# Two-layer gated attention trunk: differential attention, then low-rank latent attention

A Trainium2 kernel in Tile, and a series of changes to it. Each change is traced through the code, then its result is given.

The kernel runs two attention layers over 1024 tokens of width 1024, with float32 products built by `mm3` from three matmuls on split high and low parts. In layer 0, `attn0` walks eight query tiles per head: `q_tile` computes scores and the softmax, and a `Tail` object later transposes the probabilities and multiplies them by V. The list `tails` holds the two newest tiles, so a tile's second transpose falls two tiles after its scores, while `hooks`, `side` and `stream0` interleave deferred work. During head 7, `extra0` opens the pools of the output projection, loads weights through `todo`, and lets `pre0` begin products that `out_proj` completes. PSUM banks are handed out by `bank`; data dependences and slot releases order the engines, and many results that cross a phase go through DRAM tiles such as `oS`.

## The inputs

The reference program's inputs, by name, type and shape:

~~~text
x: float32 [1, 1024, 1024]
c: float32 [1, 1024]
positions: int32 [1, 1024]
ada_w0: float32 [1024, 3072]
ada_b0: float32 [3072]
norm_g0: float32 [1024]
w_in0: float32 [1024, 4096]
lam_q1: float32 [64]
lam_k1: float32 [64]
lam_q2: float32 [64]
lam_k2: float32 [64]
subln_g: float32 [128]
w_out0: float32 [1024, 1024]
ada_w1: float32 [1024, 3072]
ada_b1: float32 [3072]
norm_g1: float32 [1024]
w_in1: float32 [1024, 1728]
q_a_norm_g: float32 [384]
w_q_b: float32 [384, 1536]
kv_a_norm_g: float32 [256]
w_kv_b: float32 [256, 2048]
w_out1: float32 [1024, 1024]
final_norm_g: float32 [1024]
~~~

## The kernel

This version passes the check below. Parts that the changes do not touch are left out, as marked.

~~~python
import math
from contextlib import ExitStack, nullcontext
import numpy as np
import concourse.bass as bass
import concourse.tile as tile
from concourse import mybir
from concourse._compat import with_exitstack
from concourse.masks import make_identity
F32 = mybir.dt.float32
F32R = mybir.dt.float32r
I32 = mybir.dt.int32
BF16 = mybir.dt.bfloat16
AF = mybir.ActivationFunctionType
ALU = mybir.AluOpType
AX = mybir.AxisListType
PSUM = bass.MemoryType.PSUM
DRAM = bass.MemoryType.DRAM
P = 128
D = 1024
T = 1024
NT = T // P
KT = D // P
HF = 512
NH = 8
QL = 384
KVL = 256
EPS = 1e-6
_W = [("norm_g0", KT), ("ada_bsh0", KT), ("ada_bsc0", KT), ("norm_g1", KT), ("ada_bsh1", KT),
      ("ada_bsc1", KT), ("subln_g", 1), ("q_a_norm_g", 3), ("kv_a_norm_g", 2), ("inv", 1), ("ada_bg0", KT), ("ada_bg1", KT)]
VEC, NVEC = {}, 0
# ... lines 31 to 33 left out
DEF = 7
ROT = 3
# ... lines 36 to 39 left out
Z_PRE = 16
V_LATE = 6
MODS = (2, 1, 1, 1, 0, 0, 0, 0)
V1_AT = (3, 2)
NORM_AT = 4
PRE0 = (0, 0, 0, 0, 0, 0, 1, 1, 1, 2, 1)
PRE1 = (0, 0, 0, 0, 0, 0, 0, 1, 1, 1, 1)
OW0 = (3, 4)
OP0 = (6, 4)
LAST1 = (((0, 1), 0, HF), ((2,), 0, HF), ((3,), 0, 256), ((3,), 256, HF))
Z_LAST = 4
FILL7 = ((0, 1, 1, 1, 1, 0),) * 4
G_WAIT = 3
G1_AT = 7
VB = (3, 3)
WV1 = 3
ADA_B = 4
X1_AT = 6
HL_V = (0, 1)
SKEW1 = 3
X_ACT0 = (0, 2)
X_CUT = 256
WARM = (8, 9)
SIN_AT = (4, 5, 7)
FIN_LAG = 1
SKEW = 1
PADL = 96 // 4
PADR = 96 // 4
GUARD = 2.0 ** 40
FMAX = 3.4028e38
# ... lines 70 to 72 left out
def f32v(ap):
    return ap.bitcast(F32)
@with_exitstack
def trunk(ctx: ExitStack, tc: tile.TileContext, A, out):
    nc = tc.nc
    SP, PE, V, S, G = nc.sync, nc.tensor, nc.vector, nc.scalar, nc.gpsimd
    def pool(stack, name, bufs=1, side="left", space=None):
        kw = dict(name=name, bufs=bufs, reuse_waits="tile")
        if space is not None:
            kw["space"] = space
            if space == DRAM:
# ... lines 84 to 86 left out
        return stack.enter_context(tc.tile_pool(**kw))
# ... lines 88 to 90 left out
    padl.tile([P, PADL], F32, name="padl")
    pst = ExitStack()
    ps = None
    NB = {}
# ... lines 95 to 103 left out
    def bank(tag, name, shape=None):
        nonlocal turn
        if tag == "acc":
            turn += 1
            if (turn - 1) % (2 + NB.get("accx", 0)) < 2:
                return psa.tile([P, HF], F32, name=name, tag="acc", bufs=2)
            tag = "accx"
        return ps.tile(shape or [P, HF], F32, name=name, tag=tag, bufs=NB[tag])
    dr = pool(ctx, "dr", bufs=1, space=DRAM)
    padr = pool(ctx, "padr", side="right")
    padr.tile([P, PADR], F32, name="padr")
    wst = pool(ctx, "wst", side="right")
    vS = [[dr.tile([4, 2, P, 2, 4, P], F32, name=f"vS{l}_{f}") for f in range(2)] for l in range(2)]
    oS = dr.tile([NH, 2, 2, P, HF], F32, name="oS")
    oF = dr.tile([NH, 2, P, HF], F32, name="oF")
    tS = dr.tile([7, 4, P, HF], F32, name="tS")
    sS = dr.tile([4, 2, P, HF], F32, name="sS")
    x1S = dr.tile([NT, P, D], F32, name="x1S")
    zS = dr.tile([NH, 2, P, HF], F32, name="zS")
    gateS = [dr.tile([D], F32, name=f"gateS{l}") for l in range(2)]
    ident = const.tile([P, P], F32, name="ident")
    make_identity(nc, ident)
    ones = const.tile([P, P], F32, name="ones")
    V.memset(ones, 1.0)
    cosT = const.tile([P, T], F32, name="cosT")
    sinT = const.tile([P, T], F32, name="sinT")
    vec = const.tile([P, NVEC], F32, name="vec")
    SP.dma_start(vec, A["vec"])
    def part(name):
        lo, n = VEC[name]
        return vec[:, lo : lo + n]
    mods = []
    for l in range(2):
        a_ = const.tile([P, KT], F32, name=f"moda{l}")
        b_ = const.tile([P, KT], F32, name=f"modb{l}")
        mods.append((part(f"norm_g{l}"), part(f"ada_bsh{l}"), part(f"ada_bsc{l}"), a_, b_))
    g8 = const.tile([P, 1], F32, name="g8")
    V.tensor_scalar(g8, part("subln_g"), 0.5 * (1.0 - LAM0) * math.sqrt(P) / GUARD, None, op0=ALU.mult)
    qag, kvg, inv = part("q_a_norm_g"), part("kv_a_norm_g"), part("inv")
    neglam = const.tile([P, 1], F32, name="neglam")
    mhalf = const.tile([P, 4], F32, name="mhalf")
    V.memset(mhalf, -0.5)
    def rsqrt(w, n):
        y = sm.tile([P, n], F32, name="rq_y")
        G.tensor_tensor(out=y, in0=w, in1=mhalf[:, :n], op=ALU.pow)
        return y
    def rsqrt8k(w):
        y, u = sm.tile([P, 1], F32, name="rq_y"), sm.tile([P, 1], F32, name="rq_t")
# ... lines 152 to 156 left out
    def mm3(psum, ah, al, bh, bl, first, last, skip=False):
        PE.matmul(psum, ah, bh, start=first, stop=False, skip_group_check=skip)
        PE.matmul(psum, ah, bl, start=False, stop=False, skip_group_check=skip)
        mm3.last = PE.matmul(psum, al, bh, start=False, stop=last, skip_group_check=skip).ins
    mk = {}
    def behind(eng):
        return tc.issue_after(mk[eng]) if eng in mk else nullcontext()
    def in_turn(ins):
        return tc.keep_in_program_order(ins) if mk else ins
    def load_strip(srcs, nks, wp=None, pair_of=None):
        return split_strip(fetch_strip(srcs, nks), wp, pair_of)
    def fetch_strip(srcs, nks):
        raws = []
        for src, nk in zip(srcs, nks):
            raw = wst.tile([P, HF], F32, name="wraw", tag="wraw", bufs=2)
# ... lines 172 to 181 left out
    def split_raw(raw, nk, wp=None, pair_of=None):
# ... lines 183 to 186 left out
        else:
            h_ = (wp or wst).tile([P, HF], F32R, name="wh", tag="whl", bufs=4 if wp else 6)
            l_ = (wp or wst).tile([P, HF], F32R, name="wl", tag="whl", bufs=4 if wp else 6)
# ... lines 190 to 199 left out
    def strip_half(w, rhs, half):
        hi, lo = w
        acc = bank("acc", "acc")
        n = len(hi)
        for k in range(n):
# ... lines 205 to 207 left out
    def gen_half(w, rhs, half, consume):
        hi, lo = w
        n = len(hi)
        for k in range(n):
            if k == 0:
                acc = bank("acc", "acc")
            rh, rl = rhs[k][half]
            mm3(acc, hi[k], lo[k], rh, rl, k == 0, k == n - 1)
# ... lines 216 to 218 left out
    def gen_strips(items, ready):
        n = len(ready)
        raws = items[n][0]()
        for i, (_, rhs, consume) in enumerate(items):
            w = ready[i] if i < n else nxt
            nxt = ([], [])
            at = [0, 5][: len(raws)] if i >= n - 1 else []
            for half in range(2):
                for k, _ in enumerate(gen_half(w, rhs, half, lambda acc, half=half, consume=consume: consume(acc, half))):
                    if half == 1 and k in at:
                        for a, b in zip(nxt, split_raw(*raws.pop(0))):
                            a += b
                        if not raws and i + 2 < len(items):
                            raws = items[i + 2][0]()
                            at = at[: at.index(k) + 1]
                    yield
    class Side:
        def __init__(self):
            self.q = []
        def add(self, *entries):
            self.q += entries
# ... lines 240 to 244 left out
        def flush(self):
            while self.q:
                self.tick()
    side = Side()
    class Stream:
        def __init__(self, gen):
            self.gen = gen
            self.count = 0
        def step(self, n):
            for _ in range(n):
                if next(self.gen, self) is self:
                    return
                self.count += 1
                side.tick()
    def rope(rp, acc, half, scale, eng=G):
        cs = slice(half * HF, half * HF + HF)
        raw = rp.tile([P, HF], F32, name="rp_raw", tag="rp", bufs=6)
        sw = rp.tile([P, HF], F32, name="rp_sw", tag="rp", bufs=6)
        r = rp.tile([P, HF], F32, name="rp_r", tag="rp", bufs=6)
        if scale == 1.0:
            S.copy(raw, acc)
        else:
            S.mul(raw, acc, scale)
        for q in range(4):
            SP.dma_start(sw[q * 32 : q * 32 + 32], raw[(q ^ 1) * 32 : (q ^ 1) * 32 + 32])
        r_ = eng.tensor_mul(r, raw, cosT[:, cs])
        if eng is G:
            in_turn(r_)
        def rot():
            in_turn(G.tensor_mul(sw, sw, sinT[:, cs]))
        def fin():
            with behind("V"):
                V.tensor_add(r, r, sw)
            return r
# ... lines 279 to 294 left out
    def store_v(l, sp, acc, tt, fh, tag="vst", bufs=None):
        v = sp.tile([P, 2, HF], F32R, name="v_hl", tag=tag, bufs=bufs or VB[l])
# ... lines 297 to 303 left out
    def load_v(vp, l, h):
        vt = []
        for th in range(2):
            t = vp.tile([P, 2, 4, P], F32R, name="vt", tag="vt", bufs=3)
# ... lines 308 to 310 left out
    def transpose_p(p, pth, ptl, t, kh):
        tr = bank("tr", "tr", [P, 4, P])
        for j in range(4):
            kt = kh * 4 + j
            PE.transpose(tr[:, j, :], p[:, kt * P : (kt + 1) * P], ident)
        dst = slice(t * P, (t + 1) * P)
        mk["S"] = S.copy(pth[kh][:, :, dst], tr).ins
        mk["V"] = V.tensor_sub(ptl[kh][:, :, dst], tr, f32v(pth[kh][:, :, dst])).ins
    def pv(o_, vt, pth, ptl, kh):
        for j in range(4):
            mm3(o_, vt[kh][:, 0, j, :], vt[kh][:, 1, j, :], pth[kh][:, j, :], ptl[kh][:, j, :], kh + j == 0, kh * 4 + j == NT - 1)
    def alloc_pt(ap_):
        pth = [ap_.tile([P, 4, 2 * P], F32R, name="pth", tag="pt", bufs=6) for _ in range(2)]
        ptl = [ap_.tile([P, 4, 2 * P], F32R, name="ptl", tag="pt", bufs=6) for _ in range(2)]
        return pth, ptl
    def softmax_part(ap_, s_ps, zs, bufs=3):
        nm = sm.tile([P, 1], F32, name="nm")
        mk["V"] = V.reduce_max(nm, s_ps, axis=AX.X, negate=True).ins
        e = ap_.tile([P, T], F32, name="e", tag="e", bufs=bufs) if ap_ else s_ps
        mk["S"] = S.activation(e, s_ps, AF.Exp, bias=nm, scale=1.0, accum_out=zs).ins
        return e
    def bcast_rows(sp, y, tag, bufs):
        d_ = dr.tile([HF], F32, name="bc_d", tag="bcd", bufs=4)
        SP.dma_start(d_.rearrange("(p t) -> p t", p=P), y)
        b = sp.tile([P, HF], F32, name="bc_s", tag=tag, bufs=bufs)
        SP.dma_start(b, d_[None, :].to_broadcast([P, HF]))
        return b, b.rearrange("p (q t) -> p t q", t=4)
    def t3(ap_):
        return ap_.rearrange("p (t q) -> p t q", t=4)
    def mod_load(src, mp, nb, tag="ada"):
        w = mp.tile([P, D], F32, name="ada", tag=tag, bufs=nb)
        mod_load.last = SP.dma_start(w, src).ins
        return w
    def mod_dot(w, bias, acc, c_):
        return V.tensor_tensor_reduce(out=w, in0=w, in1=c_, scale=0.5, scalar=bias, op0=ALU.mult, op1=ALU.add, accum_out=acc)
# ... lines 346 to 359 left out
    def inv_rms(ss, n):
        V.tensor_scalar(ss, ss, 1.0 / D, EPS, op0=ALU.mult, op1=ALU.add)
        return rsqrt(ss, n)
# ... lines 363 to 370 left out
    def h_chunk(l, xn4, k, dst, hp, sub=G, wide=False, act=False, f32=None):
# ... lines 372 to 382 left out
        tmp = f32.rearrange("p (j q) -> p j q", j=4) if f32 is not None else hp.tile([P, n, P], F32, name="h32", tag="h32", bufs=2)
# ... lines 384 to 391 left out
    h0 = [[(Hp.tile([P, HF], F32R, name=f"h0h{k}_{f}"), Hp.tile([P, HF], F32R, name=f"h0l{k}_{f}")) for f in range(2)] for k in range(KT)]
# ... lines 393 to 400 left out
    def load_x(half, j):
        if half == 1 and j > 1:
            x_ = [wp.tile([P, HF], F32, name="xth", tag="rp", bufs=6) for _ in range(2)]
        else:
            x_ = [p1.tile([P, D], F32, name="xt", tag="xt", bufs=6)]
# ... lines 406 to 409 left out
    def sq_piece(piece, dst, on_act):
        n = piece.shape[1]
        if on_act:
            junk = p1.tile([P, D], BF16, name="junk", tag="junk", bufs=1)
            return S.activation(junk[:, :n], piece, AF.Square, accum_out=dst)
        junk = p1.tile([P, D], BF16, name="junk2", tag="h32", bufs=2)
        return V.tensor_tensor_reduce(out=junk[:, :n], in0=piece, in1=piece, scale=1.0, scalar=0.0, op0=ALU.mult, op1=ALU.add, accum_out=dst)
    def sq_halves(pieces, dst):
        other = sm.tile([P, 1], F32, name="xs2")
# ... lines 419 to 421 left out
    def fetch_wv(src):
        raw = p1b.tile([P, HF], F32, name="wvr", tag="wvr", bufs=2)
        SP.dma_start(raw, src)
        return raw
    def load_wv(src, eng=G):
        return split_wv(fetch_wv(src), eng)
    def split_wv(raw, eng=G):
        h_ = p1b.tile([P, HF], F32R, name="wvh", tag="wv", bufs=16)
        l_ = p1b.tile([P, HF], F32R, name="wvl", tag="wv", bufs=16)
# ... lines 431 to 435 left out
    def keep_busy(n):
        for _ in range(n):
            PE.matmul(warm[:, 0:P], ones, ones, start=True, stop=True)
    crow = p1.tile([P, D], F32, name="crow", tag="ada", bufs=ADA_B)
    th = p1.tile([P, D], F32, name="cth", tag="ada", bufs=ADA_B)
# ... lines 441 to 444 left out
    def ada0(j, i):
        return mod_load(A["ada_ss0"][j, i], p1, ADA_B)
    wm0 = [ada0(0, i) for i in range(2)]
    posi = p1.tile([P, 256], I32, name="posi", tag="rot", bufs=3)
    ang = p1.tile([P, 256], F32, name="ang", tag="rot", bufs=3)
    kk = p1.tile([P, 256], F32, name="kk", tag="rot", bufs=3)
    def angles():
# ... lines 452 to 454 left out
        MAGIC = float(1.5 * 2 ** 23)
# ... lines 456 to 458 left out
        PI = float(np.float32(3.1415925))
# ... lines 460 to 470 left out
    c_last = V.scalar_tensor_tensor(out=crow[0:1, :], in0=th[0:1, :], scalar=1.0, in1=crow[0:1, :], op0=ALU.add, op1=ALU.mult).ins
    cb = bank("cb", "cb", [P, D])
    for f in range(2):
        fs = slice(f * HF, f * HF + HF)
# ... lines 475 to 477 left out
    c2 = pg.tile([P, D], F32, name="c2")
    y0 = [None] * 4
    ss0 = sm.tile([P, 4], F32, name="xss")
# ... lines 481 to 484 left out
    for j in range(3):
        y0[j] = y_[:, j : j + 1]
        S.mul(xs0[j][0][:, :X_CUT], xs0[j][0][:, :X_CUT], y0[j])
    sq_halves([xs0[3][0][:, :HF], xs0[3][0][:, HF:]], ss0[:, 3:4])
    y0[3] = inv_rms(ss0[:, 3:4], 1)[:, 0:1]
    h_chunk.act = S.mul(xs0[3][0][:, :X_CUT], xs0[3][0][:, :X_CUT], y0[3]).ins
    def x_rest(j):
        V.tensor_scalar(xs0[j][0][:, X_CUT:], xs0[j][0][:, X_CUT:], y0[j], None, op0=ALU.mult)
    tabS = [dr.tile([4, 32, 256], F32, name=f"tabS{i}") for i in range(3)]
    nsin = p1.tile([P, 256], F32, name="nsin", tag="rot", bufs=3)
# ... lines 495 to 509 left out
    def load_tables():
        for g in range(4):
            for d_, s_ in ((cosT, tabS[0]), (sinT, tabS[1 + g % 2])):
                SP.dma_start(d_[g * 32 : g * 32 + 32].rearrange("p (b t) -> p b t", b=4), s_.rearrange("b p t -> p b t"))
    vacc = [bank("acc", "vacc") for _ in range(4)]
    kacc = bank("acc", "kacc")
    wv0, wk0 = [], [[], []]
    def ada_pair():
        t = p1.tile([P, 2, HF], F32R, name="wq0", tag="ada", bufs=ADA_B)
        return t[:, 0, :], t[:, 1, :]
# ... lines 520 to 580 left out
    ssa, ssb = [sm.tile([P, 2], F32, name="xss") for _ in range(2)]
# ... lines 582 to 584 left out
    with tc.issue_after(h_chunk.act):
        for j in range(2):
            sx = sm.tile([P, 1], F32, name="xs2")
# ... lines 588 to 592 left out
    for j in range(2):
        V.tensor_scalar(xs1[2 + j][0], xs1[2 + j][0], yb[:, j : j + 1], None, op0=ALU.mult)
        S.mul(xs1[2 + j][1], xs1[2 + j][1], yb[:, j : j + 1])
    load_tables()
    qacc = strip_half(wq0, h0, 0)
    q_mm = mm3.last
    for tt in range(4):
        store_v(0, p1b, vacc[tt], tt, 0)
    vacc = [bank("acc", "vacc") for _ in range(4)]
    for k in range(KT + SKEW1):
        if k < KT:
# ... lines 604 to 615 left out
    def v0_tile(tt, fh, wv):
        half, tl = tt // 4, tt % 4
        acc = bank("acc", "vps")
        c_ = slice(tl * P, (tl + 1) * P)
        for k in range(KT):
# ... lines 621 to 626 left out
    KS, QS, GZ = {}, {}, {}
    def k_done(h):
        def f(acc, half):
            rot, fin = rope(wp, acc, half, 1.0, G if h else V)
            def g():
                t = a0a.tile([P, 2, HF], F32R, name="ks", tag="ks", bufs=4)
                stack_k(t, fin())
                KS.setdefault(h, [None, None])[half] = t
            side.add(*[None] * ROT, rot, *[None] * (DEF - 1 - ROT), g)
        return f
    def q_done(h):
        def f(acc, half):
            rot, fin = rope(wp, acc, half, SC0, G if h else V)
            def g():
                qa = a0a.tile([P, 2, HF], F32R, name="qa", tag="qs", bufs=4)
                qb = a0a.tile([P, 2, HF], F32R, name="qb", tag="qs", bufs=4)
# ... lines 643 to 646 left out
    def silu_gate(tp, acc):
        th = tp.tile([P, HF], F32, name="zth", tag="rp", bufs=6)
        gz = wst.tile([P, HF], F32, name="gz", tag="gz", bufs=3)
# ... lines 650 to 652 left out
    def z_done(h):
        def f(acc, half):
            GZ.setdefault(h, [None, None])[half] = silu_gate(wp, acc)
        return f
    def strip0(kind, h):
        return lambda: fetch_strip([A["w_s0"][kind, h, f] for f in range(2)], [4, 4])
# ... lines 659 to 683 left out
    lam4 = p1b.tile([P, 4, 64], F32, name="lam4", tag="lam", bufs=1)
    with tc.issue_after(mod_load.last):
        SP.dma_start(lam4, A["lam"].to_broadcast([P, 4, 64]))
    lp = sm.tile([P, 2], F32, name="lp")
# ... lines 688 to 699 left out
    def q_tile(h, half, ti, zz, ep, mid=lambda i: None):
        ql = slice(ti * P, (ti + 1) * P)
        zs = [zz[:, ti : ti + 1], sm.tile([P, 1], F32, name="z1")]
        es = []
        qa, qb = QS[h][half]
        for c in range(2):
            s_ps = bank("sc", "s", [P, T])
            for src, fst in ((qa, True), (qb, False)):
                for kc in range(2):
                    PE.matmul(s_ps[:, kc * HF : (kc + 1) * HF], src[:, c, ql], KS[h][kc][:, c, :], start=fst, stop=not fst)
            with tc.issue_after(combined[-1]) if c == 0 and combined else nullcontext():
                es.append(softmax_part(None if c else ep, s_ps, zs[c], 1 if ep is a0a else 3))
            mid(c)
        e0, e1 = es
# ... lines 714 to 719 left out
    for tt in range(8):
        if tt == V_LATE:
            psum("ps2", sc=2, tr=1, pv=1)
            zz0 = sm.tile([P, 4], F32, name="zz")
            first += [zz0, q_tile(0, 0, 0, zz0, a0a)]
# ... lines 725 to 734 left out
    def finish(o, y, l, h, half, dst, ap_, dgs):
        if dst is None:
            b, rb = bcast_rows(ap_, y, "osq", 4)
            def scale():
                in_turn(G.tensor_mul(t3(o), t3(o), rb))
                hooks.append(split)
            def split():
# ... lines 742 to 748 left out
                SP.dma_start(oS[h, half, 1], o)
            if l == 0 and (h, half) >= (NH - 2, 1):
                hooks.append(lambda: hooks.append(scale))
            else:
                hooks.append(scale)
            return
        rb = bank("z" if l else "m", "rb")
        for j in range(4):
            js = slice(j * P, (j + 1) * P)
            V.tensor_scalar(dgs[:, js], ident, y[:, j : j + 1], None, op0=ALU.mult)
            PE.matmul(rb[:, js], ones, dgs[:, js], start=True, stop=True)
        V.tensor_mul(o, o, rb)
        if l == 1:
            return
        hi, lo = dst
        S.copy(hi, o)
        V.tensor_sub(lo, o, f32v(hi))
    def head_out(o_, o, sq):
        S.activation(sq, o_, AF.Square, scale=1.0 / GUARD)
        S.mul(o, o_, g8[:, 0:1])
    def subln(o, sq, zz, half, h, dst):
        if dst is None:
            in_turn(G.tensor_mul(o, o, GZ[h][half]))
        else:
            V.tensor_mul(o, o, GZ[h][half])
        def rest():
            pt = bank("acc" if dst is None else "tr", "ssq")
            for j in range(4):
                PE.matmul(pt[:, j : j + 1], sq[:, j * P : (j + 1) * P], ones[:, 0:1], start=True, stop=True)
            w = sm.tile([P, 4], F32, name="sl_w")
            fin = sm.tile([P, 4], F32, name="sl_f")
            V.tensor_mul(fin, zz, zz)
            V.scalar_tensor_tensor(out=w, in0=fin, scalar=P * EPS / GUARD ** 2, in1=pt[:, 0:4], op0=ALU.mult, op1=ALU.add)
            V.scalar_tensor_tensor(out=fin, in0=fin, scalar=FMAX / GUARD ** 2, in1=w, op0=ALU.mult, op1=ALU.is_ge)
            V.tensor_scalar(w, w, 3.0e38, None, op0=ALU.min)
            y = rsqrt(w, 4)
            in_turn(G.tensor_mul(y, y, fin))
            finish(o, y, 0, h, half, dst, a0b if dst is None else None, sq)
        if dst is None and h < NH - 1:
            hooks.append(rest)
        else:
            rest()
    class Tail:
        def __init__(self, qp, t, e, zz, c):
            self.qp, self.t, self.e, self.zz, self.c = qp, t, e, zz, c
            self.mate = tails[1]
        def turn(self, kh):
            if kh == 0:
                self.pt = alloc_pt(self.c["pool"]) if self.t == 0 else self.mate.pt
                self.mate = None
            transpose_p(self.e, *self.pt, self.t, kh)
        def pv(self, kh):
            c, qp = self.c, self.qp
            if self.t == 0:
                return
            if kh == 0:
                if qp == 0:
                    c["vt"] = load_v(c["pool"], c["l"], c["h"])
                if qp % 2 == 0:
                    c["o_"] = bank("pv", "pv")
                    c["open"](qp // 2)
            cs = slice((qp % 2) * 256, (qp % 2) * 256 + 256)
            pv(c["o_"][:, cs], c["vt"], *self.pt, kh)
            if kh == 1 and qp % 2 == 1:
                c["close"](qp // 2, c["o_"], self.zz)
    tails, hooks = [None, None], []
# ... lines 815 to 842 left out
    def attn0(h, fills, extra=None, late=None):
        def close(half, o_, zz):
            if late and half == 1:
                ctx_["late"] = late(o_, zz)
                return
            o = a0b.tile([P, HF], F32, name="o", tag="o", bufs=2)
            sq = a0b.tile([P, HF], F32, name="osq", tag="osq", bufs=4)
            head_out(o_, o, sq)
            subln(o, sq, zz, half, h, None)
        ctx_ = dict(pool=a0b, l=0, h=h, open=lambda half: None, close=close)
        for qp in range(4):
            half = qp // 2
            if qp % 2 == 0:
                zz = first.pop(0) if first else sm.tile([P, 4], F32, name="zz")
            for t in range(2):
                fl = fills(qp * 2 + t)
                def fill(i):
                    if fl[i]:
                        stream0.step(fl[i])
                def mid(c):
                    if c == 0:
                        fill(0)
                        if tails[0]:
                            tails[0].turn(1)
                        fill(1)
                if first:
                    e0 = first.pop()
                else:
                    e0 = q_tile(h, half, (qp * 2 + t) % 4, zz, a0b, mid)
                    fill(2)
                    after_scores(fill, 3)
                side.tick()
                tails[:] = [tails[1], Tail(qp, t, e0, zz, ctx_)]
                if extra:
                    extra(qp * 2 + t)
        if late:
            run_tails(lambda i: extra(8 + i))
            while hooks:
                hooks.pop(0)()
            return ctx_["late"]
    def gate_steps0():
        gcol = sm.tile([P, KT], F32, name="gcol", tag="gcol", bufs=1)
        yield
        w = []
        for j in range(KT):
# ... lines 888 to 890 left out
            for _ in range(5):
                yield
            js = slice(j, j + 1)
            with behind("V"):
                mod_dot(w.pop(0), part("ada_bg0")[:, js], gcol[:, js], c2)
        SP.dma_start(gateS[0].rearrange("(p j) -> p j", p=P), gcol)
    gate0 = gate_steps0()
    for h in range(NH - 1):
        attn0(h, lambda i: FILL0[i], lambda i: next(gate0, None))
    assert next(gate0, 0) == 0
    def load_ot(dst, src):
        for part_, src_ in zip(dst, src):
            SP.dma_start(f32v(part_), src_)
    class OutW:
        def __init__(self, l, pre, npre, nraw):
            self.l, self.pre, self.npre, self.nraw, self.late, self.nlate = l, pre, npre, nraw, None, 0
            self.gb = pre.tile([P, D], F32, name="gb", tag="gb", bufs=1)
            SP.dma_start(self.gb, gateS[l][None, :].to_broadcast([P, D]))
        def fetch(self, f, h):
            raw = self.pre.tile([P, HF], F32, name="wor", tag="wor", bufs=self.nraw)
            SP.dma_start(raw, A[f"w_out{self.l}"][f, h])
            return raw
        def load(self, f, h, spare=False):
            return self.split(self.fetch(f, h), h, spare)
        def split(self, raw, h, spare=False):
# ... lines 916 to 920 left out
            hi = wpool.tile([P, HF], F32R, name="woh", tag=tag, bufs=nb)
            lo = wpool.tile([P, HF], F32R, name="wol", tag=tag, bufs=nb)
# ... lines 923 to 925 left out
            return hi, lo
    def mm_o(acc, OT, W, h, gi, i, n=slice(0, HF)):
        oh, ol = OT[h][gi]
        c_ = slice(i * P, (i + 1) * P)
        mm3(acc[:, n], oh[:, c_], ol[:, c_], W[h][0][:, n], W[h][1][:, n], h == 0, h == NH - 1)
    class Pre:
        def __init__(self, OT, W0):
            self.OT, self.W0, self.accs, self.n = OT, W0, [], 0
        def step(self):
            if not self.accs:
                self.accs = [bank("acc", "oacc") for _ in range(2)]
            for i in range(2):
                mm_o(self.accs[i], self.OT, self.W0, self.n, 0, i)
            self.n += 1
    def out_proj(OT, ow, W0, pre, wpool, xpool, nlate, nx, xsrc, tile_done, group_done):
        nonlocal turn
        ow.late, ow.nlate = wpool, nlate
        for gi in range(2):
            fulls = []
            for i in range(4):
                full = xpool.tile([P, D], F32, name="xfull", tag="xfull", bufs=nx)
                SP.dma_start(full, xsrc[gi * 4 + i])
                fulls.append(full)
            for f in range(2):
                fs = slice(f * HF, (f + 1) * HF)
                first = gi == f == 0
                accs = list(pre.accs) if first else []
                if first:
                    turn = len(accs)
                accs += [bank("acc", "oacc") for _ in range(4 - len(accs))]
                W = []
                for h in range(NH):
                    W.append(W0[h] if first and h < len(W0) else ow.load(f, h))
                for h in range(NH):
                    for i in range(2 if first and h < pre.n else 0, 4):
                        mm_o(accs[i], OT, W, h, gi, i)
                    side.tick()
                for i in range(4):
                    y = wpool.tile([P, HF], F32, name="oy", tag="oy", bufs=2)
                    V.tensor_mul(y, accs[i], ow.gb[:, fs])
                    V.tensor_add(fulls[i][:, fs], fulls[i][:, fs], y)
                    if f:
                        tile_done(gi * 4 + i, fulls[i])
            group_done(gi, fulls)
    stX, stO = ExitStack(), ExitStack()
    xp = None
    def xt2k(name):
        return xp.tile([P, HF], F32R, name=name, tag="x", bufs=16)
    def pair(pl, name):
        return pl.tile([P, HF], F32R, name=name + "h"), pl.tile([P, HF], F32R, name=name + "l")
    def extra0(i):
        nonlocal xp, ow
        if i < Z_LAST:
            return
        if i == Z_LAST:
# ... lines 981 to 984 left out
            xp = pool(stX, "xp", side="right")
            OT.extend([(xt2k("oth0"), xt2k("otl0")), None] for _ in range(NH))
            op = pool(stO, "OT0", side="right")
            for h in EARLY:
                OT[h][1] = pair(op, f"ot{h}_")
            o7.append(op.tile([P, HF], F32, name="o7"))
            o7.append(op.tile([P, HF], F32, name="sq7"))
            pw = pool(stO, "pw0", side="right")
            ow = OutW(0, pw, *OW0)
            ot = [lambda h=h: load_ot(OT[h][0], [oS[h, 0, i] for i in range(2)]) for h in range(NH - 1)]
            todo.extend(pre_plan(ot, ow, OW0[0], W0))
        for _ in range(-(-len(todo) // max(1, 7 - i))):
            todo.pop(0)()
        for _ in range(PRE0[i]):
            pre0.step()
    def pre_plan(ot, ow, npre, W0):
        plan, raws = [], []
        for h in range(len(ot) + 2):
# ... lines 1003 to 1006 left out
            if 2 <= h < npre + 5:
                plan.append(lambda h=h - 2: W0.append(ow.split(raws[h], h, h >= npre)))
        return plan
    EARLY = (0, 1, 2, NH - 1)
    OT, W0, o7, todo, ow = [], [], [], [], None
    pre0 = Pre(OT, W0)
    def late0(o_, zz):
        o, sq = o7
        head_out(o_, o, sq)
        return lambda: subln(o, sq, zz, 1, NH - 1, OT[NH - 1][1])
    tail0 = attn0(NH - 1, lambda i: FILL7[i] if i < Z_LAST else (0,) * 6, extra0, late0)
    mk.clear()
    load_ot(OT[NH - 1][0], [oS[NH - 1, 0, i] for i in range(2)])
    st2b.close()
    st2a.close()
    stG.close()
    kpp = pool(ctx, "kpp")
    KP = [kpp.tile([P, HF], F32R, name=f"kps{f}") for f in range(2)]
    psum("ps3", accx=3, tr=2, m=1)
    sth = ExitStack()
    h1p = pool(sth, "h1")
# ... lines 1028 to 1032 left out
    for h in range(3, NH - 1):
        OT[h][1] = pair(p3, f"ot{h}_")
    ss1 = [sm.tile([P, 4], F32, name="ss1") for _ in range(2)]
    def done0(tt, full):
        SP.dma_start(x1S[tt], full)
        junk = p3.tile([P, D], BF16, name="tjunk", tag="tjunk", bufs=1)
        S.activation(junk, full, AF.Square, accum_out=ss1[tt // 4][:, tt % 4 : tt % 4 + 1])
    w4, h1f, lm = [], {}, {}
    def strip1(i, wpool=None):
        return load_strip([A["w_s1"][i, f] for f in range(2)], [4, 4], wpool)
    def group0(gi, fulls):
# ... lines 1044 to 1053 left out
        if gi == 0:
            side.add(lambda: w4.append(strip1(0)), None, lambda: w4.append(strip1(1, h1p)))
    ot = [lambda h=h: load_ot(OT[h][1], [oS[h, 1, i] for i in range(2)]) for h in range(NH - 1)]
    side.add(None, None, *ot[:3], tail0, *ot[3:])
    out_proj(OT, ow, W0, pre0, p3, p3x, *OP0, [A["x"][tt] for tt in range(NT)], done0, group0)
    st3.close()
    stO.close()
    stC = ExitStack()
    up = pool(stC, "u", side="right")
    def ut(name, spare=False, dt=F32R):
        return up.tile([P, HF], dt, name=name, tag="us" if spare else "u", bufs=4 if spare else 20)
    TC = {}
    cS = dr.tile([5, 2, 2, P, HF], F32, name="cS")
# ... lines 1067 to 1071 left out
    def rpt(name, dt=F32):
        return wp.tile([P, HF], dt, name=name, tag="rp", bufs=6)
# ... lines 1074 to 1083 left out
    def h1q(q, half):
        return [h1[4 * q + k][half] for k in range(4)]
    def tmp4(name):
        return p4.tile([P, HF], F32, name=name, tag="zraw", bufs=6)
    def stage(eng):
        return tc.issue_after(lm[eng])
    def combos():
        t1d, t2d = [None] * 4, [None] * 4
        for n, d_ in ((2, t2d), (1, t1d)):
            for k in range(4):
                d_[k] = [ut(f"t{n}{x_}", n == 1 and k > 1) for x_ in "hl"]
        todo_ = []
        def split_t():
# ... lines 1097 to 1103 left out
        def step(n, k, x, y, dst, y2=None, x2=None):
            t = tmp4(f"t{n}f")
            with stage("V"):
                V.tensor_sub(t, x, y)
                if y2 is not None:
                    V.tensor_sub(t, t, y2)
                if x2 is not None:
                    V.tensor_add(t, t, x2)
            if todo_:
                split_t()
            todo_.append((n, k, t, dst))
            return t
        def t4d(k):
            pl, tag = (p4, "t4") if k < 2 else (h1p, "whl")
            return [pl.tile([P, HF], F32R, name="t4" + x_, tag=tag, bufs=4) for x_ in "hl"]
# ... lines 1119 to 1132 left out
    def run_norms():
        for f in norms[:]:
            norms.remove(f)
            f()
# ... lines 1137 to 1141 left out
    def lora(idx, dst, gvec, width, ws=None, first=None):
# ... lines 1143 to 1145 left out
        def put(i, half, acc):
            t = rpt("craw") if dst and i == 0 else lr.tile([P, HF], F32, name="craw", tag="craw", bufs=7)
            S.copy(t, acc)
            craw[i][half] = t
            if i == 0:
                sums[half] = lr.tile([P, HF], F32, name="csum", tag="csum", bufs=2)
# ... lines 1152 to 1156 left out
        def norm(half):
            pt = bank("tr", "cps", [P, 4, P])
            for j in range(4):
                PE.matmul(pt[:, 0, j : j + 1], sums[half][:, j * P : (j + 1) * P], ones[:, 0:1], start=True, stop=True)
            wv = sm.tile([P, 4], F32, name="c_w")
            V.tensor_scalar(wv, pt[:, 0, 0:4], 1.0 / width, EPS, op0=ALU.mult, op1=ALU.add)
            y = rsqrt(wv, 4)
            _, rb = bcast_rows(wp, y, "rp", 6)
            def rest():
                for i in range(n):
                    t = craw[i][half]
                    tc.keep_in_program_order(V.scalar_tensor_tensor(
                        out=t3(t), in0=t3(t), scalar=gvec[:, i : i + 1], in1=rb, op0=ALU.mult, op1=ALU.mult))
                norms.append(split)
            def split():
                for i in range(n):
                    t = craw[i][half]
                    hi = p4.tile([P, HF], F32R, name="c_h", tag="zraw", bufs=6)
# ... lines 1175 to 1179 left out
        for i, si in enumerate(idx):
            w = strip1(si) if i or ws is None else ws
            for half in range(2):
                if (i, half) == (0, 0) and first:
                    first(lambda acc: put(0, 0, acc))
                else:
# ... lines 1186 to 1188 left out
    def first_halves(put):
# ... lines 1190 to 1198 left out
        for _ in range(17):
            side.add(None, None, lambda: next(cg), None, None)
        accs = []
        for _ in gen_half(w4[0], h1, 1, accs.append):
            side.tick()
        kp_half(1, accs[0])()
    p4 = None
    lora((1, 2, 3), 0, qag, QL, w4[1], first_halves)
    zraw = []
    def z_fetch(p, parts):
        for m, f in parts:
            raw = p4.tile([P, HF], F32, name="zraw", tag="zraw", bufs=6)
# ... lines 1211 to 1213 left out
    for h in range(2):
        w = strip1(6 + h)
        for half in range(2):
            def put(acc, half=half):
                SP.dma_start(zS[h, half], silu_gate(wp, acc))
            half_and_norm(w, half, put)
            if h and not half:
                side.flush()
                z_fetch(1, ((0, 0), (0, 1), (1, 0), (1, 1)))
# ... lines 1223 to 1226 left out
    def z_weights():
        for _ in range(1, NH // 2):
# ... lines 1229 to 1233 left out
            s1 = p4.tile([P, HF], F32, name="zs1", tag="zraw", bufs=6)
# ... lines 1235 to 1240 left out
    def gate_out(h, half, c_, dst):
        th = wst.tile([P, HF], F32, name="zth", tag="gz", bufs=3)
# ... lines 1243 to 1247 left out
    def product(rhs):
        hi, lo = zq.pop(0)
        zq.append(next(zw, None))
        acc = bank("acc", "zacc")
        for k in range(4):
            mm3(acc, hi[k], lo[k], *rhs[k], k == 0, k == 3)
        return acc
# ... lines 1255 to 1283 left out
    def load_wk(fh):
        for k in range(2):
            raw = wst.tile([P, HF], F32, name="wvr", tag="wraw", bufs=2)
            SP.dma_start(raw, A["w_v1"][k, fh])
            h_, l_ = [pv1.tile([P, HF], F32R, name="wv" + x_, tag="wv1", bufs=4) if fh else ut("wv" + x_, True) for x_ in "hl"]
# ... lines 1289 to 1291 left out
    def v1_tile(tt, fh, sp, *buf):
        acc = bank("acc", "vps")
        c_ = slice((tt % 4) * P, (tt % 4 + 1) * P)
        for k in range(2):
# ... lines 1296 to 1298 left out
    CK, CQ = [[None, None] for _ in range(2)], [[None, None] for _ in range(3)]
# ... lines 1300 to 1305 left out
    def late_z(i):
        if i == 0:
            load_ck(CK, 3, [(k, half) for half in range(2) for k in range(2)])
            for name, nk in (("w_qr", 3), ("w_kn", 2), ("w_qn", 3)):
                raw = p4.tile([P, HF], F32, name="zraw", tag="zraw", bufs=6)
# ... lines 1311 to 1328 left out
    gcol1 = sm.tile([P, KT], F32, name="gcol", tag="gcol", bufs=1)
    def gate_steps():
# ... lines 1331 to 1356 left out
        for h in range(4):
            (b11, b12), (b21, b22) = b_ = [[ap3.tile([P, HF], F32, name="ob", tag="ob", bufs=nob) for _ in range(2)] for _ in range(2)]
# ... lines 1359 to 1368 left out
            t2 = ap3.tile([P, HF], F32, name="ot2", tag="ob", bufs=nob)
# ... lines 1370 to 1383 left out
    def pair_steps(h):
        a = [ap3.tile([P, HF], F32, name="oa", tag="ob", bufs=nob) for _ in range(4)]
# ... lines 1386 to 1418 left out
    def qp_done(h):
        def f(acc, half):
            rot, fin = rope(wp, acc, half, SC1)
            def g():
                qa = ap.tile([P, 2, HF], F32R, name="qpa", tag="qps", bufs=4)
                qb = ap.tile([P, 2, HF], F32R, name="qpb", tag="qps", bufs=4)
# ... lines 1425 to 1432 left out
    def strip_l1(name, i, nk):
        return lambda: fetch_strip([A[name][i]], [nk])
# ... lines 1435 to 1461 left out
    def attn1(h, fills, extra=None, late=None):
        def open_(half):
            ctx_["gz"] = wst.tile([P, HF], F32, name="gz1", tag="gz", bufs=3)
            SP.dma_start(ctx_["gz"], zS[h, half])
        def close(half, o_, zz):
            if late and half == 1:
                ctx_["late"] = late(o_, zz, ctx_["gz"])
                return
            o = ap2.tile([P, HF], F32, name="o1", tag="o", bufs=2)
            V.scalar_tensor_tensor(out=o, in0=o_, scalar=0.5, in1=ctx_["gz"], op0=ALU.mult, op1=ALU.mult)
            V.reciprocal(zz, zz)
            finish(o, zz, 1, h, half, None, ap2, None)
        ctx_ = dict(pool=ap, l=1, h=h, open=open_, close=close)
        for qp in range(4):
            half = qp // 2
            if qp % 2 == 0:
                zz = first1.pop(0) if first1 else sm.tile([P, 4], F32, name="zz1")
# ... lines 1479 to 1481 left out
                def fill(i):
                    if fl[i]:
                        stream1.step(fl[i])
# ... lines 1485 to 1507 left out
    zz0 = sm.tile([P, 4], F32, name="zz1")
# ... lines 1509 to 1526 left out
    class Seven:
        def __init__(self):
            self.raws, self.A, self.W = {}, {}, {}
            self.kept = {n: [None] * 4 for n in range(7)}
        def home_a(self, n):
            if n in (2, 3, 6):
                return xt2k("oah"), xt2k("oal")
            return [op.tile([P, HF], F32R, name="oa" + x_, tag="ab", bufs=16) for x_ in "hl"]
        def home_w(self, n, h):
            pl, tag, nb = (p6, "wp", 16) if n in (2, 3, 5) else (pw, "wo", 12) if n or h < 2 else (wst, "whl", 6)
            return [pl.tile([P, HF], F32R, name="wo" + x_, tag=tag, bufs=nb) for x_ in "hl"]
        def fetch_a(self, n, h):
            if self.kept[n][h] is None:
                self.raws[n, h, "A"] = self.load(self.home_a(n), oF[4 * (n > 0) + h, n // 6] if n in (0, 1, 6) else sS[(1, 0, 3, 2)[n - 2], h])
        def fetch_w(self, n, h):
            self.raws[n, h, "W"] = self.load(self.home_w(n, h), tS[n, h])
        def load(self, home, src):
            SP.dma_start(f32v(home[1]), src)
            return *home, f32v(home[1])
# ... lines 1546 to 1550 left out
        def split_w(self, n, h):
            hi, lo, raw = self.raws.pop((n, h, "W"))
            self.put(raw, hi, lo, G)
            self.W[n, h] = hi, lo
# ... lines 1555 to 1560 left out
        def fetch(self, n):
            for h in range(4):
                self.fetch_a(n, h)
                self.fetch_w(n, h)
# ... lines 1565 to 1570 left out
        def mm(self, n, acc, h, i, c=slice(0, HF), start=False):
            (oh, ol), (wh, wl) = self.A[n, h], self.W[n, h]
            r = slice(i * P, (i + 1) * P)
            mm3(acc[:, c], oh[:, r], ol[:, r], wh[:, c], wl[:, c], start and h == 0, h == 3, True)
    class Pre7:
        n = 0
        def step(self):
            if not self.n:
                self.accs = [bank("acc", "oy") for _ in range(2)]
            for i in range(2):
                sv.mm(0, self.accs[i], self.n, i, start=True)
            self.n += 1
# ... lines 1583 to 1585 left out
    o7 = [op.tile([P, HF], F32, name="o17"), op.tile([P, HF], F32, name="dg17")]
    a21_, a11_, a12_ = [op.tile([P, HF], F32, name=f"o1k{i}") for i in range(3)]
# ... lines 1588 to 1591 left out
        def fa(n, *hs):
            for h in hs:
                sv.fetch_a(n, h)
        def fw(n, *hs):
            for h in hs:
                sv.fetch_w(n, h)
# ... lines 1598 to 1646 left out
    xs_ = [p6.tile([P, D], F32, name=f"x1_{tt}") for tt in range(NT)]
    fg = p6.tile([P, D], F32, name="fg")
    held = []
    w_ = [p6.tile([P, 1], F32, name=f"tw{tt}") for tt in range(NT)]
    w4 = p6.tile([P, 4], F32, name="tw")
    y4 = []
    halves = [slice(0, HF), slice(HF, D)]
    def add_to(tt, acc, f, a=0, b=HF, piece=False):
# ... lines 1655 to 1660 left out
        ss = sm.tile([P, 1], F32, name="tss")
        junk = p6.tile([P, HF], BF16, name="tjunk", tag="tjunk", bufs=1)
# ... lines 1663 to 1683 left out
        def second():
            V.scalar_tensor_tensor(out=full[:, c2_], in0=full[:, c2_], scalar=y, in1=fg[:, c2_], op0=ALU.mult, op1=ALU.mult)
            SP.dma_start(out[tt][:, c2_], full[:, c2_])
# ... lines 1687 to 1692 left out
    def load_x1(g, f):
        for tt in range(4 * g, 4 * g + 4):
            SP.dma_start(xs_[tt][:, halves[f]], x1S[tt][:, halves[f]])
# ... lines 1696 to 1704 left out
    Y = pre1.accs + [ps.tile([P, HF], F32, name="oy", tag="y", bufs=2) for _ in range(2)]
# ... lines 1706 to 1713 left out
    def step(gen, i):
        for _ in range((3, 3, 2, 0)[i]):
            next(gen)
    Z = [bank("z", "oz") for _ in range(4)]
# ... lines 1718 to 1742 left out
    Z = [bank("z", "oz") for _ in range(4)]
# ... lines 1744 to 1771 left out
_ROPE_INV = (10000.0 ** (-np.arange(32) / 32)).astype(np.float32)
def layout(inputs):
    I = {k: np.asarray(v) for k, v in inputs.items()}
    ca = np.ascontiguousarray
    A = {}
    def cols(v, n):
        return ca(v.reshape(n, P).T)
    def strips(w, nk):
        n = w.shape[1] // P
        return ca(w.reshape(nk, P, n, P).transpose(2, 1, 0, 3)).reshape(n, P, nk * P)
    def half_strips(w):
        n = w.shape[1] // P
        return ca(w.reshape(2, 4, P, n, P).transpose(3, 0, 2, 1, 4)).reshape(n, 2, P, HF)
    def kf(w):
        nk = w.shape[0] // P
        return ca(w.reshape(nk, P, 2, HF).transpose(0, 2, 1, 3))
# ... lines 1788 to 1810 left out
    small["inv"] = ca(np.tile(_ROPE_INV, 4).reshape(P, 1))
# ... lines 1812 to 1823 left out
def kernel(**inputs):
# ... lines 1825 to 1827 left out
    A = layout(inputs)
    arrays, aps = {}, {}
    for name, a in A.items():
        arrays[f"in_{name}"] = a
        aps[name] = nc.dram_tensor(f"in_{name}", a.shape, mybir.dt.from_np(a.dtype), kind="ExternalInput").ap()
    out = nc.dram_tensor("out_y", (NT, P, D), F32, kind="ExternalOutput").ap()
# ... lines 1834 to 1838 left out
~~~

## The check

Each version is built for the chip and then run in the instruction-level simulator with its race detector on. The run must end, and the outputs must be finite and agree with the reference within bounds. A version can fail by a data race (a PSUM bank conflict among them), a semaphore race, a deadlock, NaN or inf, wrong values, a read of memory that it has not written, or a refusal by the build. The simulator fills memory that was never written with NaN and refuses most reads of bytes that still belong to an earlier tile. Tile gives a tile its slot at its first write; tiles of one tag take their slots in the order in which the code first writes them, while other ready work may be reordered; a deadlock over slots is found when the kernel is built.

## Change 1, to the kernel above

This one passes the check and is taken as given; a later change starts from it.

~~~diff
--- before.py
+++ after.py
@@ -42,13 +42,14 @@
 MODS = (2, 1, 1, 1, 0, 0, 0, 0)
 V1_AT = (3, 2)
 NORM_AT = 4
-PRE0 = (0, 0, 0, 0, 0, 0, 1, 1, 1, 2, 1)
+PRE0 = (0, 0, 0, 0, 2, 1, 2, 2, 2, 2, 1)
+PRE_N = 6
 PRE1 = (0, 0, 0, 0, 0, 0, 0, 1, 1, 1, 1)
 OW0 = (3, 4)
 OP0 = (6, 4)
 LAST1 = (((0, 1), 0, HF), ((2,), 0, HF), ((3,), 0, 256), ((3,), 256, HF))
-Z_LAST = 4
-FILL7 = ((0, 1, 1, 1, 1, 0),) * 4
+Z_LAST = 2
+FILL7 = ((0, 1, 2, 1, 1, 0),) + ((0, 1, 1, 1, 1, 0),) * 2
 G_WAIT = 3
 G1_AT = 7
 VB = (3, 3)
@@ -763,6 +764,7 @@
         hi, lo = dst
         S.copy(hi, o)
         V.tensor_sub(lo, o, f32v(hi))
+    ssq_at = []
     def head_out(o_, o, sq):
         S.activation(sq, o_, AF.Square, scale=1.0 / GUARD)
         S.mul(o, o_, g8[:, 0:1])
@@ -772,7 +774,7 @@
         else:
             V.tensor_mul(o, o, GZ[h][half])
         def rest():
-            pt = bank("acc" if dst is None else "tr", "ssq")
+            pt = ssq_at[0] if dst is None and ssq_at else bank("acc" if dst is None else "tr", "ssq")
             for j in range(4):
                 PE.matmul(pt[:, j : j + 1], sq[:, j * P : (j + 1) * P], ones[:, 0:1], start=True, stop=True)
             w = sm.tile([P, 4], F32, name="sl_w")
@@ -930,13 +932,15 @@
         mm3(acc[:, n], oh[:, c_], ol[:, c_], W[h][0][:, n], W[h][1][:, n], h == 0, h == NH - 1)
     class Pre:
         def __init__(self, OT, W0):
-            self.OT, self.W0, self.accs, self.n = OT, W0, [], 0
+            self.OT, self.W0, self.accs, self.at = OT, W0, [], 0
         def step(self):
             if not self.accs:
-                self.accs = [bank("acc", "oacc") for _ in range(2)]
-            for i in range(2):
-                mm_o(self.accs[i], self.OT, self.W0, self.n, 0, i)
-            self.n += 1
+                self.accs += [bank("acc", "oacc") for _ in range(2)]
+                ssq_at.append(self.accs[1])
+            i, h = divmod(self.at, PRE_N)
+            mm_o(self.accs[i], self.OT, self.W0, h, 0, i)
+            self.at += 1
+            self.n = self.at // 2
     def out_proj(OT, ow, W0, pre, wpool, xpool, nlate, nx, xsrc, tile_done, group_done):
         nonlocal turn
         ow.late, ow.nlate = wpool, nlate
@@ -1014,7 +1018,7 @@
         o, sq = o7
         head_out(o_, o, sq)
         return lambda: subln(o, sq, zz, 1, NH - 1, OT[NH - 1][1])
-    tail0 = attn0(NH - 1, lambda i: FILL7[i] if i < Z_LAST else (0,) * 6, extra0, late0)
+    tail0 = attn0(NH - 1, lambda i: FILL7[i] if i <= Z_LAST else (0,) * 6, extra0, late0)
     mk.clear()
     load_ot(OT[NH - 1][0], [oS[NH - 1, 0, i] for i in range(2)])
     st2b.close()
~~~

## Change 2, to the kernel above

~~~diff
--- before.py
+++ after.py
@@ -42,7 +42,7 @@
 MODS = (2, 1, 1, 1, 0, 0, 0, 0)
 V1_AT = (3, 2)
 NORM_AT = 4
-PRE0 = (0, 0, 0, 0, 0, 0, 1, 1, 1, 2, 1)
+PRE0 = (0, 0, 0, 0, 1, 1, 1, 1, 1, 1, 0)
 PRE1 = (0, 0, 0, 0, 0, 0, 0, 1, 1, 1, 1)
 OW0 = (3, 4)
 OP0 = (6, 4)
~~~

The change edits `PRE0` so that `pre0` takes its six steps at indices 4 to 9 instead of 6 to 10. Two things are to be checked: whether each step finds its `W0` and `OT` entries already appended, and whether every `ssq` tile of tag `acc` can still get a slot once `pre0.accs` holds its two banks.

`extra0` pops `todo` before it steps. `OT.extend` makes all eight entries at index 4, and the same call pops a third of the plan; of the nine rounds of `pre_plan`, the third holds the first split. Index 5 pops half of the rest and index 6 all of it, against one step per index, so `W0` keeps ahead.

`psum("ps2", sc=2, tr=1, pv=1)` names no `accx`, so `bank("acc", ...)` has two slots. The step at index 4 runs `for i in range(2)` and writes both accumulators. They stay live until `V.tensor_mul(y, accs[i], ow.gb[:, fs])`, after the product of head 7. Tile 3 of head 7 is `tails[0]` in tile 5, where `turn(1)` fills the `pth` that `pv(1)` reads. That call closes half 0, and `subln` runs `rest()` at once: a third `acc` tile.

The `ssq` waits for an accumulator's release. Release waits for head 7's product, which reads `OT[7][0]`, loaded from `oS[7, 0]`. `finish` writes those bytes from `o` scaled by `y`, and `y` derives from this `ssq`. Two slots serve three tiles, and the circle is closed.

Verdict: it deadlocks.

Result: the version deadlocked.

~~~text
DeadlockException: Deadlock detected!
Tile wraw_7787 (needed by I-7788, InstDMACopy from kernel.py::172) is waiting for a slot of tag 'wraw' (without tag= or offset=, a tile's tag is its name) of pool 'wst' (bufs=2); all of that tag's slots are held by wraw_7751, wraw_7753.
Tile wor_6892 (needed by I-6893, InstDMACopy from kernel.py::911) is waiting for a slot of tag 'wor' (without tag= or offset=, a tile's tag is its name) of pool 'pw0' (bufs=4); all of that tag's slots are held by wor_6725, wor_6729, wor_6835, wor_6843.
Tile ssq_6811 (needed by I-6812, InstMatmult from kernel.py::777) is waiting for a slot of tag 'acc' of pool 'psacc' (bufs=2); all of that tag's slots are held by oacc_6735, oacc_6736.
If the tiles on a line above must be live at the same time, raise bufs= for their tag or give some of them another tag.
[cut]
~~~

## Change 3, on top of change 1

~~~diff
--- before.py
+++ after.py
@@ -756,7 +756,10 @@
         rb = bank("z" if l else "m", "rb")
         for j in range(4):
             js = slice(j * P, (j + 1) * P)
-            V.tensor_scalar(dgs[:, js], ident, y[:, j : j + 1], None, op0=ALU.mult)
+            if l:
+                S.mul(dgs[:, js], ident, y[:, j : j + 1])
+            else:
+                V.tensor_scalar(dgs[:, js], ident, y[:, j : j + 1], None, op0=ALU.mult)
             PE.matmul(rb[:, js], ones, dgs[:, js], start=True, stop=True)
         V.tensor_mul(o, o, rb)
         if l == 1:
@@ -774,7 +777,7 @@
         else:
             V.tensor_mul(o, o, GZ[h][half])
         def rest():
-            pt = ssq_at[0] if dst is None and ssq_at else bank("acc" if dst is None else "tr", "ssq")
+            pt = bank("acc" if dst is None else "tr", "ssq")
             for j in range(4):
                 PE.matmul(pt[:, j : j + 1], sq[:, j * P : (j + 1) * P], ones[:, 0:1], start=True, stop=True)
             w = sm.tile([P, 4], F32, name="sl_w")
~~~

The change makes `rest` take `pt` from `bank` in every case, and builds layer 1's `dgs` with `S.mul`. Two things are to be checked: whether each `ssq` of tag `acc` can get a slot at its place among the steps of `pre0`, which hold two `acc` tiles until `out_proj`, and whether the `rb` matmuls read `dgs` only after `S.mul` has written it.

`Pre.step` makes both `oacc` tiles at index 4, but a slot is given at the first write. `divmod(self.at, PRE_N)` sends steps 0 to 5 to `accs[0]` and step 6 on to `accs[1]`. `PRE0` gives 2, 1, 2, 2 steps at indices 4 to 7, so step 6 is the second one of index 7. Until then `accs[0]` holds one of the two `acc` slots and the other is free.

Tile 3 of head 7 is `tails[0]` from the end of tile 4 to the end of tile 5; `turn(1)` precedes `pv(1)` there, and `close` runs `rest()` at once. Its `ssq` takes the free slot and gives it up when `w` has been computed, a chain that needs no accumulator. The order of first writes is `accs[0]`, `ssq`, `accs[1]`. Head 6's last `rest` entered `hooks` at tile 1, six tiles before step 6; were it run late, its `oS[6, 1]` is read for `gi` = 1, after these accumulators are released. Half 1 of head 7 uses `tr`.

For `l` = 1, `S.mul` writes `dgs[:, js]` and the next line's matmul reads that slice, a tracked dependence from ScalarE to TensorE. Ones and zeros times `y` are exact.

Verdict: it passes the check.

Result: the version passed the check.

## Change 4, on top of change 3

~~~diff
--- before.py
+++ after.py
@@ -777,7 +777,7 @@
         else:
             V.tensor_mul(o, o, GZ[h][half])
         def rest():
-            pt = bank("acc" if dst is None else "tr", "ssq")
+            pt = ssq_at[0] if dst is None and ssq_at else bank("acc" if dst is None else "tr", "ssq")
             for j in range(4):
                 PE.matmul(pt[:, j : j + 1], sq[:, j * P : (j + 1) * P], ones[:, 0:1], start=True, stop=True)
             w = sm.tile([P, 4], F32, name="sl_w")
~~~

The change makes `rest` place the layer-0 `ssq` sums with `dst is None` in `ssq_at[0]` once `pre0` has taken its banks. Two things are to be checked: whether no partial product lies in `accs[1]` when an `ssq` matmul with `start=True` writes there, and whether the sums in `pt` are read into `w` before the first product of `accs[1]` overwrites them.

`ssq_at` receives `self.accs[1]` in the first step, at index 4. Steps 0 to 5 go to `accs[0]`; `PRE0` counts 2, 1, 2, 2 from index 4, so `accs[1]` gets its first product as step 6, in index 7. Head 7's tile 3 is `tails[0]` in tile 5 and leaves the list at that tile's end, so its `pv(1)`, `close` and immediate `rest()` lie between indices 4 and 5. Head 6's last `rest` entered `hooks` at tile 1, six tiles before step 6; run before index 4, a `rest` finds the list empty and calls `bank`, and run between there and step 6 it writes an `accs[1]` without a product. When the `ssq` matmuls write, `accs[1]` holds no product, and this write gives it the second `acc` slot.

The four `ssq` matmuls fill columns 0 to 3; the skill's PSUM page says a start flag clears bits and not data, so earlier columns survive. `in1=pt[:, 0:4]` is read into `w` by VectorE. Step 6 writes all 512 columns of the same tile, so the tracked write-after-read holds it behind that read. It has `h == 0`, hence `start` set, and overwrites the sums.

Verdict: it passes the check.

Result: the version passed the check.
